# A change to a kernel

A Trainium2 kernel in raw Bass. Each change is traced through the code before it is run; then its result is given, and at the end why.

## The inputs

From the reference program:

~~~python
D_MODEL = 1024
BATCH = 1
SEQ = 2048
DEPTH = 1
DEC_BATCH = 8
DEC_SEQ = 4
PAST_LEN = 8192
PAGE_SIZE = 128
HEAD_DIM = 64
MIX_WIDTH = D_MODEL
ATTN_SCALE = HEAD_DIM ** -0.5
H_A = MIX_WIDTH // 4 // HEAD_DIM
HKV_A = H_A // 2
WIN_A = 128
H_C = MIX_WIDTH // 4 // HEAD_DIM
HKV_C = H_C
C_BRANCHES = ((128, 1), (512, 4), (2048, 16))
WIN_C_MAX = 2048
D_INNER_B = MIX_WIDTH // 2
SSM_HEAD_DIM = 64
H_B = D_INNER_B // SSM_HEAD_DIM
SSM_GROUPS = 2
D_STATE = 128
CONV_K = 4
CONV_DIM = D_INNER_B + 2 * SSM_GROUPS * D_STATE
SSD_CHUNK = 128
D_FF = 4 * D_MODEL
NUM_BUCKETS = 32
REL_MAX_DIST = 2048
BLOCK = 128
EPS = 1e-6
IN_SPLITS = (H_A * HEAD_DIM, HKV_A * HEAD_DIM, HKV_A * HEAD_DIM,
             H_C * HEAD_DIM, HKV_C * HEAD_DIM, HKV_C * HEAD_DIM,
             D_INNER_B, CONV_DIM, H_B)
IN_COLS = sum(IN_SPLITS)
kernel_name = "hymba_swa_ssd_dilated_decoder_step"
~~~

The reference program's inputs, by name, type and shape:

~~~text
x_prompt: float32 [1, 2048, 1024]
x_sample: float32 [8, 4, 1024]
cache_a_k: float32 [1, 8, 128, 2, 64]
cache_a_v: float32 [1, 8, 128, 2, 64]
cache_c_k: float32 [1, 8, 2048, 4, 64]
cache_c_v: float32 [1, 8, 2048, 4, 64]
state_ssm: float32 [1, 8, 8, 64, 128]
state_conv: float32 [1, 8, 3, 1024]
norm_mix_g: float32 [1, 1024]
w_in: float32 [1, 1024, 2824]
a_q_norm_g: float32 [1, 64]
a_k_norm_g: float32 [1, 64]
a_sinks: float32 [1, 4]
c_q_norm_g: float32 [1, 64]
c_k_norm_g: float32 [1, 64]
rel_bias: float32 [32, 8]
conv_w: float32 [1, 4, 1024]
conv_b: float32 [1, 1024]
dt_bias: float32 [1, 8]
a_log: float32 [1, 8]
d_skip: float32 [1, 8]
ssm_norm_g: float32 [1, 512]
w_out: float32 [1, 1024, 1024]
norm_mlp_g: float32 [1, 1024]
w_up: float32 [1, 1024, 4096]
w_down: float32 [1, 4096, 1024]
~~~

## The kernel

This version passes the check below. Parts that the changes do not touch are left out, as marked.

~~~python
from contextlib import ExitStack
import collections
import itertools
import math
import numpy as np
import concourse.bass as bass
from concourse import mybir
from concourse.alu_op_type import AluOpType as ALU
ACT = mybir.ActivationFunctionType
AX = mybir.AxisListType
F32 = mybir.dt.float32
F16 = mybir.dt.float16
BF16 = mybir.dt.bfloat16
P = 128
D = 1024
KT = D // P
SEQ, DEC_N, DEC_T = 2048, 8, 4
NS = DEC_N * DEC_T
TOK = SEQ + NS
NT = SEQ // P
HD = 64
STATE = 128
HB = 8
# ... lines 24 to 26 left out
TC = QKV + HB
# ... lines 28 to 36 left out
class Alloc:
    def __init__(self, nc, ctx, stage, before=None):
        self.nc, self.ctx, self.stage, self.before = nc, ctx, stage, before
        self.own = []
        if before is not None:
            ctx.callback(before.release)
    def sb(self, name, shape, dt=F32):
        return self.ctx.enter_context(self.nc.sbuf_tensor(f"{self.stage}_{name}", shape, dt))
    def ps(self, name, shape, dt=F32):
        return self.ctx.enter_context(self.nc.psum_tensor(f"{self.stage}_{name}", shape, dt))
# ... lines 47 to 51 left out
    def clear_last(self, pool):
        nums = sorted(s.num for s in self.before.own) if self.before is not None else []
        while nums:
            n = 1
            while n < len(nums) and nums[n] == nums[0] + n:
                n += 1
            pool.sem_clear(range(nums[0], nums[0] + n))
            nums = nums[n:]
    def release(self):
        for s in self.own:
            self.nc.release_semaphore(s)
def known_at_least(n, least):
    return not isinstance(n, int) or n >= least
def spread(ap, shape):
    return ap.unsqueeze(len(ap.shape)).to_broadcast(shape)
# ... lines 67 to 75 stand in the diff
        z_raw = a.sb("z_raw", [P, 2, 8, P])
# ... lines 77 to 83 stand in the diff
        ss = a.sb("ss", [P, 2, 4])
        rr = a.sb("rr", [P, 2, 4])
        hss = a.sb("hss", [P, 2, 14])
        hrr = a.sb("hrr", [P, 2, 14])
        raw_s = a.sb("raw_s", [P, KT, DEC_N, 7])
        col_s = a.sb("col_s", [P, 12, NS])
        ident = a.sb("ident", [P, P])
        g_mix = a.sb("g_mix", [P, KT])
        cw = a.sb("cw", [P, KT, 4])
        cb = a.sb("cb", [P, KT])
        g_head = a.sb("g_head", [P, 14, HD])
        eps = a.sb("eps", [P, 1])
        table = a.sb("table", [33, 8])
        hot = a.sb("hot", [33, 3 * LINE])
        line = a.sb("line", [P, 2, 4, LINE])
        conv_was = a.sb("conv_was", [P, KT, DEC_N, 3])
        conv_is = a.sb("conv_is", [P, KT, DEC_N, 3])
# ... lines 101 to 105 left out
        w_in, x_in, z_in, z_out, u_out, tok_out = (
            a.sems("w_in", RW), [a.sems(f"x_in{i}", 4) for i in range(2)], a.sems("z_in", 2), a.sems("z_out", 2), a.sems("u_out", 2), a.sems("tok_out", RT))
# ... lines 108 to 165 left out
        for kind, n, j, q in units:
# ... lines 167 to 177 left out
            elif kind == "z":
                take_bank(("col", j), col_taken)
# ... lines 180 to 183 left out
        u_no = {n: i for i, n in enumerate(n for n in range(NBK) if n != SMP)}
        tiles_before = {n: sum(BLOCKS[i][1] for i in range(n)) for n in range(NBK)}
        def u_of(n, part, k, w):
            return u_s[:, part, k, 0:w] if n == SMP else u[:, u_no[n] % 2, part, k, 0:w]
        def cols(q):
            return (512 * q, min(512, TC - 512 * q))
        with nc.Block() as block:
            @block.sync
            def _(sp):
                def load_x(n):
                    row, tiles, nt = BLOCKS[n]
# ... lines 195 to 199 left out
                    if k >= RW:
                        sp.wait_ge(wl_ready, k - RW + 1)
                    sp.dma_start(w_raw[:, k % RW, 0:QKV], w_src[:, k, 0:QKV]).then_inc(w_in[k % RW], 16)
                    sp.dma_start(w_raw[:, k % RW, QKV:TC], w_src[:, k, QKV + ZX:]).then_inc(w_in[k % RW], 16)
                def load_z(c):
                    if c >= 2:
                        sp.wait_ge(zl_ready, c - 1)
                    sp.dma_start(z_raw[:, c % 2, :, :], w_src[:, :, QKV + c * P:QKV + (c + 1) * P]).then_inc(z_in[c % 2], 16)
                def store_z(c):
                    sp.wait_ge(zl_ready, c + 1)
                    sp.dma_start(io["kept_w"][72 + c, :, :], z_w[:, c % 2, :, :, :].rearrange("p k i c -> p (k i c)")).then_inc(z_out[c % 2], 16)
                def store_u(n):
# ... lines 212 to 218 stand in the diff
                    sp.wait_ge(tok_ready, t + 1)
                    sp.dma_start(io["tok"][row + j * P:row + j * P + nt, :], tok[0:nt, t % RT, :]).then_inc(tok_out[t % RT], 16)
                def store_line(kind):
                    sp.wait_ge(line_dve, 2 * kind + 2)
                    sp.wait_ge(line_act, 2 * kind + 2)
                    sp.dma_start(io["lines"][kind * 4:kind * 4 + 4, :, :].rearrange("h p l -> p h l"), line[:, kind % 2, :, :]).then_inc(lines_out, 16)
                sp.dma_start(hot[:, :], io["hot"]).then_inc(hot_in, 16)
                sp.wait_ge(made, 1)
                sp.dma_start(table[0:32, :], io["rel_bias"]).then_inc(hot_in, 16)
                load_x(0)
                sp.dma_start(ident[:, :], io["ident"]).then_inc(first_in, 16)
                sp.dma_start(g_mix[:, :], io["norm_mix_g"]).then_inc(first_in, 16)
# ... lines 231 to 236 left out
                sp.dma_start(cb[:, :], io["conv_b"]).then_inc(const_in, 16)
                sp.dma_start(cw[:, :, :], io["conv_w"]).then_inc(const_in, 16)
# ... lines 239 to 241 left out
                load_z(1)
                store_line(0)
                store_line(1)
                last_tile = None
                for kind, n, j, q in units:
                    if kind == "prod" and q == 0:
                        if last_tile is None:
                            store_tok(0, 0)
                            store_tok(0, 1)
                        else:
                            store_tok(*last_tile)
                        last_tile = (n, j)
# ... lines 254 to 260 stand in the diff
                        if j + 2 < 12:
                            load_z(j + 2)
                        if j in (3, 4):
                            store_line(j - 1)
                store_tok(*last_tile)
                sp.wait_ge(conv_kept, 1)
                sp.dma_start(io["s_conv"], conv_is[:, :, :, :]).then_inc(conv_out, 16)
                sp.wait_ge(silu_done, 1)
                sp.dma_start(io["zs"].rearrange("(k p) t -> p k t", p=P)[:, :, SEQ:TOK], col_s[:, 0:4, :]).then_inc(col_out, 16)
                sp.dma_start(io["xc"].rearrange("(k p) t -> p k t", p=P)[:, :, SEQ:TOK], col_s[:, 4:12, :]).then_inc(col_out, 16)
                sp.wait_ge(conv_out, 16)
                sp.wait_ge(col_out, 32)
# ... lines 273 to 279 stand in the diff
            def _(pool):
                a.clear_last(pool)
                pool.memset(table[:, :], 1.0).then_inc(made, 1)
                pool.memset(eps[:, :], EPS).then_inc(made, 1)
                pool.wait_ge(const_in, 16 * N_CONST)
                for i, (h0, nh, scale) in enumerate(((0, 4, HD ** -0.5), (4, 2, 1.0), (6, 4, HD ** -0.5), (10, 4, 1.0))):
                    pool.tensor_scalar(g_head[:, h0:h0 + nh, :], g_row[:, i, :].unsqueeze(1).to_broadcast([P, nh, HD]), scale, None, ALU.mult).then_inc(g_ready, 1)
                pool.wait_ge(conv_in, 16)
                pool.tensor_copy(raw_s[:, :, :, 0:3].rearrange("p k n t -> p (k n) t"), conv_was[:, :, :, :].rearrange("p k n t -> p (k n) t")).then_inc(conv_set, 1)
                pool.wait_ge(g_ready, 4)
                for (n, j), t in tile_no.items():
                    nt = BLOCKS[n][2]
                    pool.wait_ge(head_scaled, t + 1)
# ... lines 293 to 298 left out
            def _(act):
                act.wait_ge(made, 2)
                act.preload_act_table_set("natural_log_exp_and_others")
                def rms(n):
                    _, tiles, nt = BLOCKS[n]
                    for j in range(tiles):
                        t = tiles_before[n] + j
                        act.wait_ge(x_in[n % 2][j], 16 * sum(1 for i in range(n % 2, n + 1, 2) if BLOCKS[i][1] > j))
# ... lines 307 to 313 left out
                def turn(n, k):
                    i = turn_no[n, k]
                    w = BLOCKS[n][1] * BLOCKS[n][2]
                    act.wait_ge(turn_done, i + 1)
                    if n != SMP and u_no[n] >= 2 and k == 0:
                        act.wait_ge(u_out[u_no[n] % 2], 32)
                    act.activation(u_of(n, 0, k, w), turned[i % NTURN][:, 0:w], ACT.Copy, scale=g_mix[:, k:k + 1]).then_inc(uh_ready, 1)
                def take(n, j, q):
                    t = tile_no[n, j]
                    nt = BLOCKS[n][2]
# ... lines 324 to 329 left out
                def heads(n, j):
                    t = tile_no[n, j]
                    nt = BLOCKS[n][2]
# ... lines 333 to 345 left out
                def col(c):
                    bank, _ = order["col", c]
# ... lines 348 to 354 left out
                for kind, n, j, q in units:
# ... lines 356 to 374 left out
                    elif kind == "prod":
                        take(n, j, q)
                        if q == 0 and last_z is not None:
                            col(last_z)
# ... lines 379 to 385 left out
                    elif kind == "silu":
                        col(last_z)
# ... lines 388 to 391 left out
            def _(dve):
                def norm(n):
                    _, tiles, nt = BLOCKS[n]
# ... lines 395 to 397 left out
                def turn(n, k):
                    i = turn_no[n, k]
                    w = BLOCKS[n][1] * BLOCKS[n][2]
# ... lines 401 to 406 left out
                def head_sums(n, j):
                    t = tile_no[n, j]
                    nt = BLOCKS[n][2]
# ... lines 410 to 417 left out
                def head_scale(n, j):
                    t = tile_no[n, j]
                    nt = BLOCKS[n][2]
# ... lines 421 to 428 left out
                def conv(c):
# ... lines 430 to 436 left out
                    dve.tensor_scalar(dst, src[3], cw[:, k, 3:4], cb[:, k:k + 1], ALU.mult, ALU.add).then_inc(tap, 1)
                    for i in range(2):
                        dve.wait_ge(tap, 3 * k + i + 1)
                        dve.scalar_tensor_tensor(dst, src[i], cw[:, k, i:i + 1], dst, ALU.mult, ALU.add).then_inc(tap, 1)
                    dve.wait_ge(tap, 3 * k + 3)
                    dve.scalar_tensor_tensor(dst, src[2], cw[:, k, 2:3], dst, ALU.mult, ALU.add).then_inc(conv_done, 1)
# ... lines 443 to 478 left out
            def _(pe):
                def turn(n, k):
                    i = turn_no[n, k]
                    _, tiles, nt = BLOCKS[n]
# ... lines 483 to 489 left out
                def thrice(bank, n, j, k, q):
                    nt = BLOCKS[n][2]
                    c0, w = cols(q)
                    rows = slice(j * nt, (j + 1) * nt)
                    hi, lo = (u_of(n, part, k, BLOCKS[n][1] * nt)[:, rows] for part in range(2))
# ... lines 495 to 515 left out
                def z(c):
                    free(pe, "col", c)
                    pe.wait_ge(zl_ready, c + 1)
                    bank = order["col", c][0]
# ... lines 520 to 524 left out
                for kind, n, j, q in units:
# ... lines 526 to 531 left out
                                  start=True, stop=True).then_inc(line_done, 1)
                    elif kind == "turn":
                        if n == j == 0:
                            pe.wait_ge(first_in, 32)
                        turn(n, j)
                    elif kind == "pair":
                        pair()
                    elif kind == "prod":
                        one(n, j, q)
                        if q == 0 and last_z is not None:
                            z(last_z)
                            last_z = None
                    elif kind == "z":
# ... lines 545 to 550 stand in the diff
    return bass.AP(t.tensor, kind * 4 * P * LINE + offset, aps)
def settle(nc, io, before):
    with ExitStack() as ctx:
        a = Alloc(nc, ctx, "settle", before)
        with nc.Block() as block:
# ... lines 556 to 561 stand in the diff
BW = 544
HF = 8
NDENSE, NSPARSE = 2, 6
# ... lines 565 to 570 stand in the diff
            staged = early.enter_context(nc.sbuf_tensor("core_staged", [P, RW, 10 * P], F32))
        w_raw = [staged[:, i, 0:8 * P].rearrange("p (k c) -> p k c", c=P) for i in range(RW)]
        piece = a.sb("piece", [P, 10 * P])
        with ExitStack() as early:
            soft = early.enter_context(nc.sbuf_tensor("core_soft", [P, 10 * P], F32))
        halves = a.sb("halves", [P, 2, 10 * P], F16)
        x = a.sb("x", [P, XR, 5, P])
        ident = a.sb("ident", [P, P])
        ident_w = a.sb("ident_w", [P, P])
        ones = a.sb("ones", [P, 256])
        g = a.sb("g", [P, KT])
        eps = a.sb("eps", [P, 1])
        sink = a.sb("sink", [P, 4])
# ... lines 584 to 599 left out
        qk_t = a.sb("qk_t", [P, RK, 2, 4, P], F16)
        v_hi = a.sb("v_hi", [P, RV, 4, HD + 1], F16)
        v_lo = a.sb("v_lo", [P, RV, 4, HD + 1], F16)
        p = a.sb("p", [P, 4, 2 * P])
        p_hi = a.sb("p_hi", [P, 8, P], F16)
        p_lo = a.sb("p_lo", [P, 8, P], F16)
# ... lines 606 to 615 left out
        dt_bias = a.sb("dt_bias", [P, HB])
        rate = a.sb("rate", [P, HB])
        with ExitStack() as early:
            dt_all = early.enter_context(nc.sbuf_tensor("core_dt_all", [P, 4, NT + 1, HB], F32))
        pt = a.sb("pt", [P, 2, 16, NS], F16)
        dt_x, dt_e, dt_y, dt_l = (dt_all[:, i, :, :] for i in range(4))
        small = a.sb("small", [P, 5, NT + 1, HB])
# ... lines 623 to 628 left out
        dec = a.sb("dec", [P, HB, P])
        grown = a.sb("grown", [P, HB, P])
# ... lines 631 to 634 left out
        m_hi = a.sb("m_hi", [P, 4, P], F16)
        m_lo = a.sb("m_lo", [P, 4, P], F16)
# ... lines 637 to 647 left out
        qs = a.sb("qs", [P, 2, 7, NS], F16)
        vn = a.sb("vn", [NS, 2, 384], F16)
        pnt = a.sb("pnt", [NS, 2, 2, P], F16)
        so = a.sb("so", [P, 4, NS])
        so_hi = a.sb("so_hi", [P, 4, NS], F16)
        so_lo = a.sb("so_lo", [P, 4, NS], F16)
# ... lines 654 to 679 left out
        j_f = a.sb("j_f", [P, 4, 4])
        j_hi = a.sb("j_hi", [P, 4, P], F16)
        j_lo = a.sb("j_lo", [P, 4, P], F16)
        js_in, j_step, j_exp, j_ready, j_turned, jh_ready, jl_ready, j_out = (
            a.sem(s) for s in ("js_in", "j_step", "j_exp", "j_ready", "j_turned", "jh_ready", "jl_ready", "j_out"))
        J_STEPS = 12
        held = [(staged[:, :, :].rearrange("p i c -> p (i c)"), 0, 5), (js[:, :, :].rearrange("p k c -> p (k c)")[:, 0:1024], 5, 2),
                (jt[:, :, :].rearrange("p k c -> p (k c)"), 7, 1)]
        state_s = [tile[:, 512 * k:512 * k + 512] for tile, _, many in held for k in range(many)]
        picked_s = [tile[0:NS, 4 * k:4 * k + 4, :].rearrange("p h t -> p (h t)") for tile in (dec, grown) for k in range(2)]
        ss_in, ss_pe, ss_act, ss_dve, ss_pool, ss_out = (a.sem(s) for s in ("ss_in", "ss_pe", "ss_act", "ss_dve", "ss_pool", "ss_out"))
        SX_PE, SB_PE, SCB_PE, SD_PE, SY_PE, SG_PE, SH_PE = 1, 2, 3, 4, 5, 7, (6, 8, 9, 10)
        SB_ACT, SGROWN, SDEC, SSQ, SLOG, SRMS, SHI = 1, 2, 3, 4, 5, 6, 7
# ... lines 693 to 719 stand in the diff
            a.sem(s) for s in ("col_done", "col_taken", "tap", "conv_done", "silu_done", "conv_out", "halo_set"))
        mix_of = [io[s].rearrange("(k p) t -> p k t", p=P) for s in ("mix_hi", "mix_lo")]
        tiles_of = io["xc"].rearrange("(k p) t -> p k t", p=P)
        z_of = io["zs"].rearrange("(k p) t -> p k t", p=P)
        ssm_of = [io[s][256:768, :].rearrange("(k p) t -> p k t", p=P) for s in ("mix_hi", "mix_lo")]
        def start(b):
            return PIECES[b][0][0]
        def width(b):
            return sum(w for _, w in PIECES[b])
        def pieces(b):
            return [(i, s - start(b), w) for i, (s, w) in enumerate(PIECES[b])]
        def tiles_of_block(b):
            out = []
# ... lines 733 to 758 left out
        def plan():
# ... lines 760 to 776 left out
            for n in range(4):
                for i in range(12):
                    for half in range(2):
                        yield "col", n, i, half
# ... lines 781 to 791 left out
            for b in range(NB):
# ... lines 793 to 814 left out
                for q in range(4):
                    for f in range(HF):
                        yield "up", b, HF * q + f, 0
# ... lines 818 to 844 left out
        for kind, b, i, k in units:
            if kind in ("out", "up", "down") or kind == "col" and k == 0:
                slot_of[kind, b, i] = len(slot_at)
                slot_at.append((kind, b, i))
            if kind == "col" and k == 0:
                bank = counts["dense"] % NDENSE
                bank_of["col", b, i] = dense[bank]
                counts["dense"] += 1
                claim(("col", b, i), f"dense{bank}", col_taken, 12 * b + i + 1)
# ... lines 854 to 933 left out
        raw_no = {q: n for n, q in enumerate(q for q in range(len(slot_at)) if slot_at[q][0] != "col" and slot_at[q][1] == 0)}
        def raw(q):
            return q in raw_no
        def home(q):
            kind, b, i = slot_at[q]
            return {"out": i, "up": 8 + i, "down": 40 + i, "col": 72 + (4 + i if i < 8 else i - 8)}[kind]
        def raw_src(q):
# ... lines 941 to 945 left out
            rows, c = (i // KT) * HF * P, i % KT
            return io["w_down"][rows:rows + HF * P, c * P:(c + 1) * P].rearrange("(k p) c -> p k c", p=P)
# ... lines 948 to 965 left out
        with nc.Block() as block:
            @block.sync
            def _(sp):
# ... lines 969 to 986 left out
                def load_pu(n):
                    if n >= 2:
                        sp.wait_ge(col_done, 12 * (n - 1))
                    for part in range(2):
                        sp.dma_start(pu[:, n % 2, part, :, 0:512], io["u"][part, :, :, 512 * n:512 * n + 512]).then_inc(pu_in[n % 2], 16)
                def store_col(n, batch):
# ... lines 993 to 995 left out
                    sp.dma_start(dst[:, :, 512 * n:512 * n + 512], col[:, e % 2, :, :]).then_inc(col_out[e % 2], 16)
# ... lines 997 to 1059 left out
                def load_sampled():
                    sp.dma_start(xbc[:, 1, :, 0:NS], tiles_of[:, :, SEQ:TOK]).then_inc(ss_in, 16)
                    sp.dma_start(zs[:, 1, :, 0:NS], z_of[:, :, SEQ:TOK]).then_inc(ss_in, 16)
                    for tile, first, many in held:
                        sp.dma_start(tile.rearrange("p (n c) -> p n c", c=512), io["state_ssm"][:, first:first + many, :]).then_inc(ss_in, 16)
                def store_scanned():
                    for tile, rows, ready in ((m_hi, ssm_of[0], (ss_act, SHI)), (m_lo, ssm_of[1], (ss_dve, SLO))):
                        sp.wait_ge(*ready)
                        sp.dma_start(rows[:, :, SEQ:TOK], tile[:, :, 0:NS]).then_inc(ss_out, 16)
# ... lines 1069 to 1071 left out
                def load_rows(c):
# ... lines 1073 to 1079 left out
                    rows = decay_of[HB * c:HB * c + HB, :].rearrange("h t -> (h t)")
# ... lines 1081 to 1102 left out
                def load_stok():
                    sp.wait_ge(lo_split, N_RAW)
                    sp.dma_start(piece[0:NS, :], io["tok"][SEQ:TOK, 0:QKV]).then_inc(smp_in, 16)
# ... lines 1106 to 1117 left out
                def load_biases():
                    sp.wait_ge(piece_lo, 16)
                    for kind in range(4):
                        t_step = LINE - 1 if kind < 2 else 0
                        for hh in range(4):
                            rows = slice(NS * hh, NS * hh + NS)
                            near = hh * P * LINE
                            sp.dma_start(b_old[rows, kind, :], lines_at(io, kind, near + P - 1, [[0, DEC_N], [t_step, DEC_T], [1, P]])).then_inc(smp_in, 16)
                            sp.dma_start(b_new[rows, kind, :], lines_at(io, kind, near + 2 * P - 1, [[0, DEC_N], [LINE - 1, DEC_T], [1, DEC_T]])).then_inc(smp_in, 16)
# ... lines 1127 to 1136 left out
                def store_sampled():
                    for tile, dst, ready in ((so_hi, io["mix_hi"], (smp_copied, COPY_O)), (so_lo, io["mix_lo"], (smp_step, LOW_O))):
                        sp.wait_ge(*ready)
                        for s in range(2):
                            sp.dma_start(dst[P * s:P * s + P, SEQ:TOK].rearrange("(q d) t -> d q t", d=HD), tile[HD * s:HD * s + HD, 0:2, :]).then_inc(smp_out, 16)
                        sp.dma_start(dst[768:1024, SEQ:TOK].rearrange("(j p) t -> p j t", p=P), tile[:, 2:4, :]).then_inc(smp_out, 16)
                def give(kind, b, i):
                    sp.wait_ge(y_act if i % 2 else y_dve, y_taken[kind, b, i])
                    if kind == "y":
                        s = start(b)
                        n = y_count[b, i]
                        sp.dma_start(io["y"][s:s + 512, i * P:(i + 1) * P].rearrange("(t p) c -> p t c", p=P), yt[:, n % 2, :, :]).then_inc(y_out[n % 2], 16)
                    else:
                        sp.dma_start(io["y"][SEQ:TOK, i * 512:(i + 1) * 512], yt_s[:, :]).then_inc(ys_out, 16)
# ... lines 1151 to 1180 left out
                        load_keys((b + 1) // 2, (b + 1) % 2)
                    elif kind == "split" and b == 15:
                        load_biases()
                    elif kind == "sx" and b == 1:
                        load_values(0, 0)
                    elif kind == "split" and b < 31:
                        load_values((b - 15) // 2, (b - 15) % 2)
                    elif kind == "se":
                        store_sampled()
                y_taken = {}
                seen = collections.Counter()
                for kind, b, i, _ in units:
                    if kind in ("y", "tail"):
# ... lines 1194 to 1200 stand in the diff
                sp.dma_start(cb[:, :], io["conv_b"]).then_inc(taps_in, 16)
                load_bias(3)
                load_qkv(1)
                fetch(1)
                sp.dma_start(dt_bias[:, :], io["dt_bias"].partition_broadcast(P)).then_inc(dt_in, 16)
                sp.dma_start(rate[:, :], io["a_log"].partition_broadcast(P)).then_inc(dt_in, 16)
                sp.dma_start(upper[:, :], io["upper"]).then_inc(dt_in, 16)
                sp.dma_start(dt_x[:, 0:NT, :], io["tok"][0:SEQ, QKV:TC].rearrange("(c p) h -> p c h", p=P)).then_inc(dt_in, 16)
                sp.wait_ge(ss_pool, SZERO)
                sp.dma_start(dt_x[0:NS, NT, :], io["tok"][SEQ:TOK, QKV:TC]).then_inc(dt_in, 16)
                for dst, src in ((upper_s, "upper_s"), (same_s, "same_s"), (of_seq, "of_seq")):
                    sp.dma_start(dst[:, :], io[src]).then_inc(dt_in, 16)
                sp.dma_start(sink[:, :], io["a_sinks"].partition_broadcast(P)).then_inc(const_in, 16)
                sp.dma_start(d_skip[:, :], io["d_skip"]).then_inc(const_in, 16)
                sp.dma_start(g_ssm[:, :], io["ssm_norm_g"]).then_inc(const_in, 16)
# ... lines 1216 to 1222 stand in the diff
                    if n:
                        finish(units[n - 1])
                    if n and units[n - 1][0:2] == ("turn", 2):
                        load_scanned()
                    if n and units[n - 1][0:2] == ("turn", 3):
                        load_mix(0)
                    if kind in ("out", "up", "down") or kind == "col" and k == 0:
                        upto = min(slot_of[kind, b, i] + R, len(slot_at))
                        while fetched < upto:
                            fetch(fetched)
                            fetched += 1
                    if kind == "col" and i == k == 0 and 1 <= b <= 2:
                        load_pu(b + 1)
# ... lines 1236 to 1250 left out
                    elif kind == "col" and (b, i, k) == (2, 0, 1):
# ... lines 1252 to 1273 left out
            def _(pool):
# ... lines 1275 to 1281 left out
                pool.memset(conv_raw[:, :, 0:3], 0.0).then_inc(halo_set, 1)
                pool.wait_ge(taps_in, 32)
                pool.tensor_scalar(cw_last[:, :], cw[:, :, 3], 1.0 / WS, None, ALU.mult).then_inc(halo_set, 1)
# ... lines 1285 to 1306 left out
                def sampled_scan(part):
# ... lines 1308 to 1314 left out
                    elif part == 1:
                        pool.wait_ge(ss_dve, SSKIP)
                        pool.tensor_tensor(y[:, :, 0:NS], y[:, :, 0:NS], zs[:, 1, :, 0:NS], ALU.mult).then_inc(ss_pool, 1)
                        for n in range(DEC_N):
                            here = state_s[n].rearrange("p (h d) -> p h d", d=HD)
                            pool.tensor_tensor(here, here, spread(decay_s[:, n, :], [P, HB, HD]), ALU.mult).then_inc(ss_pool, 1)
# ... lines 1321 to 1323 left out
                def add_squares(b, i):
# ... lines 1325 to 1328 left out
                    pool.tensor_tensor(ssum[:, 0:w], ssum[:, 0:w], r[:, i % 2, 0:w], ALU.add).then_inc(summed, 1)
# ... lines 1330 to 1341 left out
            def _(act):
# ... lines 1343 to 1349 left out
                def take_col(n, i):
                    bank = bank_of["col", n, i]
                    act.wait_ge(col_done, 12 * n + i + 1)
                    if i < KT:
# ... lines 1354 to 1360 left out
                        act.activation(col[:, e % 2, i % 4, :], bank[:, :], ACT.Identity, bias=cb[:, i:i + 1], scale=cw_last[:, i:i + 1])
                        dst = conv_raw[:, i, 3:515]
                    else:
# ... lines 1364 to 1366 left out
                        dst = col[:, e % 2, i - KT, :]
                    act.activation(dst, bank[:, :], ACT.Copy, scale=1.0 / WS).then_inc(col_taken, 1)
                def silu(n, batch):
# ... lines 1370 to 1374 left out
                    here = col[:, e % 2, :, :]
                    act.activation(here, here, ACT.Silu).then_inc(silu_done, 1)
                    act.preload_act_table_set("natural_log_exp_and_others")
                def out(b, i):
                    for q, off, w in pieces(b):
# ... lines 1380 to 1389 left out
                        if i == 0:
# ... lines 1391 to 1393 left out
                            dst = ssum
# ... lines 1395 to 1399 left out
                def norm(b):
                    for q, off, w in pieces(b):
                        n = order["sum", b, 0, q]
                        act.wait_ge(total_done, n + 1)
                        act.activation(rs[:, off:off + w], bank_of["sum", b, 0, q][:, 0:w], ACT.Ln, bias=eps[:, :], scale=1.0 / D).then_inc(total_log, 1)
                    act.wait_ge(total_log, order["sum", b, 0, len(PIECES[b]) - 1] + 1)
                    w = width(b)
                    act.activation(rs[:, 0:w], rs[:, 0:w], ACT.Exp, scale=-0.5).then_inc(rs_ready, 1)
                    for i in range(KT):
                        act.wait_ge(un_ready, KT * b + i + 1)
                        act.activation(u[:, 0, i, 0:w], r2[:, i % 2, 0:w], ACT.Copy).then_inc(uh_ready, 1)
                def up(b, f):
                    for q, off, w in pieces(b):
# ... lines 1413 to 1418 left out
                        act.activation(r_hi[:, f % HF, off:off + w], r[:, n % 2, 0:w], ACT.Square).then_inc(rh_ready, 1)
                def take(kind, b, i):
                    bank = bank_of[kind, b, i, 0]
                    y_at(act, kind, b, i)
                    if kind == "y":
                        act.activation(yt[:, y_count[b, i] % 2, :, :].rearrange("p t c -> p (t c)"), bank[:, :], ACT.Copy).then_inc(y_act, 1)
# ... lines 1425 to 1451 left out
                def dt(part):
# ... lines 1453 to 1461 left out
                    act.activation(small[:, DECAY, 0:NT, :], spare[5][:, 128:256].rearrange("p (c h) -> p c h", h=HB), ACT.Exp)
                    act.activation(decay_s[:, :, :], spare[5][:, 400:464].rearrange("p (c h) -> p c h", h=HB), ACT.Exp).then_inc(dt_act, 1)
                    act.wait_ge(dt_step, 13)
                    act.activation(dt_e[:, :, :], dt_e[:, :, :], ACT.Exp).then_inc(dt_act, 1)
                    act.activation(dt_x[:, 0:NT, :], spare[5][:, 256:384].rearrange("p (c h) -> p c h", h=HB), ACT.Copy).then_inc(dt_act, 1)
                def sampled_scan(part):
                    if part == 0:
# ... lines 1469 to 1471 left out
                        act.activation(grown[:, :, 0:NS], spare[3][:, 0:HB * NS].rearrange("p (h t) -> p h t", t=NS), ACT.Exp).then_inc(ss_act, 1)
# ... lines 1473 to 1543 left out
                for kind, b, i, k in units:
# ... lines 1545 to 1549 left out
                    elif kind == "col" and k:
# ... lines 1551 to 1574 left out
            def _(dve):
# ... lines 1576 to 1581 left out
                def norm(b):
                    w = width(b)
                    dve.wait_ge(rs_ready, b + 1)
                    def low(i):
                        dve.wait_ge(uh_ready, KT * b + i + 1)
                        dve.tensor_tensor(u[:, 1, i, 0:w], r2[:, i % 2, 0:w], u[:, 0, i, 0:w], ALU.subtract).then_inc(ul_ready, 1)
                    for i in range(KT):
                        if b or i >= 2:
                            dve.wait_ge(ul_ready, KT * b + i - 1)
                        dve.scalar_tensor_tensor(r2[:, i % 2, 0:w], h[:, i, 0:w], g[:, i:i + 1], rs[:, 0:w], ALU.mult, ALU.mult).then_inc(un_ready, 1)
# ... lines 1592 to 1594 left out
                def up(b, f):
                    for q, off, w in pieces(b):
# ... lines 1597 to 1600 left out
                        dve.tensor_tensor(r2[:, n % 2, 0:w], r[:, n % 2, 0:w], r[:, n % 2, 0:w], ALU.mult).then_inc(r2_ready, 1)
                        dve.wait_ge(rh_ready, n + 1)
                        dve.wait_ge(r2_ready, n + 1)
                        dve.tensor_tensor(r_lo[:, f % HF, off:off + w], r2[:, n % 2, 0:w], r_hi[:, f % HF, off:off + w], ALU.subtract).then_inc(rl_ready, 1)
# ... lines 1605 to 1612 left out
                def take(kind, b, i):
                    bank = bank_of[kind, b, i, 0]
                    y_at(dve, kind, b, i)
                    if kind == "y":
                        dve.tensor_copy(yt[:, y_count[b, i] % 2, :, :].rearrange("p t c -> p (t c)"), bank[:, :]).then_inc(y_dve, 1)
# ... lines 1618 to 1668 left out
                def dt(part):
                    shape = [P, NT + 1, HB]
# ... lines 1671 to 1674 left out
                    if part == 0:
# ... lines 1676 to 1687 left out
                        then(dve.tensor_tensor(a_seq[:, :, :], spread(of_seq[:, :], [NS, DEC_N, HB]),
                                               small[0:NS, A_, NT, :].unsqueeze(1).to_broadcast([NS, DEC_N, HB]), ALU.mult))
# ... lines 1690 to 1692 left out
                    then(dve.tensor_scalar(small[:, NACUM, 0:NT, :], spare[5][:, 0:128].rearrange("p (c h) -> p c h", h=HB), -1.0, None, ALU.mult))
                    then(dve.tensor_scalar(small[0:NS, NACUM, NT, :], spare[5][0:NS, 384:392], -1.0, None, ALU.mult))
                    then(dve.tensor_tensor(dt_e[:, 0:NT, :], spare[5][:, 128:256].rearrange("p (c h) -> p c h", h=HB), small[:, NACUM, 0:NT, :], ALU.add))
# ... lines 1696 to 1698 left out
                def conv(n, i):
# ... lines 1700 to 1704 left out
                    dst = col[:, e % 2, i % 4, :]
                    for j in range(3):
                        if j:
                            dve.wait_ge(tap, 3 * t + j)
                        dve.scalar_tensor_tensor(dst, conv_raw[:, i, j:j + 512], cw[:, i, j:j + 1], dst, ALU.mult, ALU.add).then_inc(tap, 1)
                    dve.wait_ge(tap, 3 * t + 3)
                    kept_halo = conv_raw[:, i, 0:3] if n < 3 else halo[:, i, :]
                    dve.tensor_copy(kept_halo, conv_raw[:, i, 512:515]).then_inc(conv_done, 1)
                def sampled_scan(part):
                    if part == 0:
                        dve.wait_ge(ss_pe, SX_PE)
                        xv = spare[0][0:NS, :].rearrange("p (h d) -> p h d", d=HD)
                        dve.tensor_tensor(xdt[0:NS, :].rearrange("p (h d) -> p h d", d=HD), xv, spread(small[0:NS, DT, NT, :], [NS, HB, HD]), ALU.mult)
                        dve.tensor_tensor(xte[0:NS, :].rearrange("p (h d) -> p h d", d=HD), xv, spread(small[0:NS, DT_END, NT, :], [NS, HB, HD]),
                                          ALU.mult).then_inc(ss_dve, 1)
                        dve.wait_ge(ss_pe, SCB_PE)
                        dve.tensor_tensor(cb_low[0:NS, :, 0:NS], spare[2][0:NS, 0:2 * NS].rearrange("p (a t) -> p a t", t=NS),
                                          upper_s[:, :].unsqueeze(1).to_broadcast([NS, 2, NS]), ALU.mult).then_inc(ss_dve, 1)
                        dve.wait_ge(ss_act, SGROWN)
                        for hh in range(HB):
# ... lines 1725 to 1743 left out
                    if pair < 4:
                        for n in (2 * pair, 2 * pair + 1):
                            last = dve.tensor_scalar(picked_s[n % 4], xte[0:NS, :], of_seq[:, n:n + 1], None, ALU.mult)
# ... lines 1747 to 1761 left out
                def scan_1(c):
# ... lines 1763 to 1767 left out
                    dve.tensor_tensor(xdt[:, :].rearrange("p (h d) -> p h d", d=HD), xv, spread(small[:, DT, c, :], [P, HB, HD]), ALU.mult)
                    dve.tensor_tensor(xte[:, :].rearrange("p (h d) -> p h d", d=HD), xv, spread(small[:, DT_END, c, :], [P, HB, HD]),
# ... lines 1770 to 1774 left out
                    for hh in range(HB):
# ... lines 1776 to 1785 left out
                    dve.tensor_tensor(state[:, 1 - c % 2, :].rearrange("p (h d) -> p h d", d=HD), state[:, c % 2, :].rearrange("p (h d) -> p h d", d=HD),
                                      spread(small[:, DECAY, c, :], [P, HB, HD]), ALU.mult).then_inc(faded, 1)
# ... lines 1788 to 1833 left out
                def softmax(part):
# ... lines 1835 to 1839 left out
                    if part == 0:
                        dve.wait_ge(smp_in, 16 * 35)
                        for kind in range(4):
                            last = dve.tensor_tensor(b_all[:, kind, :].rearrange("p (n t) -> p n t", t=DEC_T),
                                                     b_new[:, kind, :].unsqueeze(1).to_broadcast([P, DEC_N, DEC_T]),
# ... lines 1845 to 1869 left out
                def sampled(kind, n, j):
# ... lines 1871 to 1912 left out
                    elif kind == "se":
                        dve.wait_ge(smp_turned, SUM_V)
                        dve.wait_ge(smp_taken, 4 * DEC_N)
# ... lines 1916 to 1927 left out
                for kind, b, i, k in units:
# ... lines 1929 to 1933 left out
                    elif kind == "col" and k and i < KT:
# ... lines 1935 to 1958 left out
            def _(pe):
                def begin(kind, b, i, q):
                    free(pe, kind, b, i, q)
                    return bank_of[kind, b, i, q]
                def weights(kind, b, i):
                    q = slot_of[kind, b, i]
                    if raw(q):
                        pe.wait_ge(lo_split, raw_no[q] + 1)
                    else:
                        pe.wait_ge(ring_in[q % R], 16 * loads(q))
                    return ring[:, q % R, :, :, :]
                def thrice(bank, w, k, hi, lo, first, last):
                    for j, (part, s) in enumerate(((0, hi), (0, lo), (1, hi))):
                        ins = pe.matmul(bank, w[:, k, part, :], s, start=first and j == 0, stop=last and j == 2, skip_group_check=True)
                    return ins
# ... lines 1974 to 1981 stand in the diff
                    if half:
                        last.then_inc(col_done, 1)
                def out(b, i):
                    if i == 0:
                        pe.wait_ge(made, 6)
                        pe.wait_ge(mix_in, 32 * (b + 3))
                    n = KT * b + i
                    here = [KT * bb + ii for bb in range(b + 1) for ii in range(KT) if KT * bb + ii <= n and (KT * bb + ii) % XR == n % XR]
                    pe.wait_ge(x_in[n % XR], 16 * sum(2 if j // KT == NB - 1 else 1 for j in here))
                    w_s = weights("out", b, i)
                    for q, off, w in pieces(b):
                        bank = begin("out", b, i, q)
# ... lines 1994 to 1998 left out
                def total(b):
                    for q, off, w in pieces(b):
                        bank = begin("sum", b, 0, q)
                        pe.wait_ge(summed, (KT - 1) * (b + 1))
                        pe.matmul(bank[:, 0:w], ones[:, 0:P], ssum[:, off:off + w], start=True, stop=True).then_inc(total_done, 1)
# ... lines 2004 to 2023 left out
                def down(b, i):
                    w_s = weights("down", b, i)
                    for q, off, w in pieces(b):
                        bank = begin("down", b, i, q)
                        for j in range(HF):
                            if i % KT == 0:
                                pe.wait_ge(rl_ready, order["up", b, HF * (i // KT) + j, q] + 1)
                            last = thrice(bank[:, 0:w], w_s, j, r_hi[:, j, off:off + w], r_lo[:, j, off:off + w], j == 0, j == HF - 1)
# ... lines 2032 to 2038 left out
                def tail(b, half):
                    bank = begin("tail", b, half, 0)
                    pe.wait_ge(down_added, order["down", b, 3 * KT + 4 * half + 3, len(PIECES[b]) - 1] + 1)
                    for kk in range(4):
                        last = pe.transpose(bank[0:NS, kk * P:(kk + 1) * P], h[:, 4 * half + kk, 512:BW], ident[:, :])
# ... lines 2044 to 2102 left out
                def dt(part):
# ... lines 2104 to 2111 left out
                    pe.matmul(spare[5][0:NS, 384:392], upper_s[:, :], small[0:NS, A_, NT, :], start=True, stop=True)
                    pe.matmul(spare[5][0:NS, 392:400], same_s[:, :], small[0:NS, A_, NT, :], start=True, stop=True)
                    pe.matmul(spare[5][:, 400:464], ones[0:NS, 0:P], a_seq[:, :, :], start=True, stop=True).then_inc(dt_sum, 1)
                def sampled_scan(part):
                    if part == 0:
# ... lines 2117 to 2130 left out
                        for hh in range(HB):
                            last = pe.matmul(spare[3][:, hh * NS:hh * NS + NS], small[0:NS, A_, NT, hh:hh + 1].to_broadcast([NS, P]), upper_s[:, :],
                                             start=True, stop=True)
                        last.then_inc(ss_pe, 1)
                    elif part == 1:
# ... lines 2136 to 2138 left out
                        for hh in range(HB):
# ... lines 2140 to 2143 left out
                            for n in range(DEC_N):
                                now = slice(n * DEC_T, (n + 1) * DEC_T)
                                last = pe.matmul(spare[5][rows, at + n * DEC_T:at + (n + 1) * DEC_T], state_s[n][:, hh * HD:(hh + 1) * HD], grown[:, hh, now],
                                                 start=False, stop=n == DEC_N - 1, skip_group_check=True)
# ... lines 2148 to 2179 left out
                def scan_2(c):
# ... lines 2181 to 2186 left out
                    for hh in range(HB):
# ... lines 2188 to 2204 left out
                def both(out, left, right, first=True, last=True):
                    for m, (l, q) in enumerate(((0, 0), (0, 1), (1, 0))):
                        ins = pe.matmul(out, left(l), right(q), start=first and m == 0, stop=last and m == 2, skip_group_check=True)
                    return ins
                def sampled(kind, n, j):
# ... lines 2210 to 2236 left out
                    elif kind == "sx" and n == 0:
                        free(pe, "SN")
                        for q in range(2):
                            for s in range(2):
                                rows = slice(HD * s, HD * s + HD)
                                for m, (left, right, hh) in enumerate(((q, 4, q + 2 * s), (2 + q, 5 + q, 2 * q + s))):
                                    last = both(spare[s][NS * hh:NS * hh + NS, m * NS:(m + 1) * NS], lambda l: qs[rows, l, left, :], lambda l: qs[rows, l, right, :])
                        last.then_inc(smp_turned, 1)
                        pe.wait_ge(smp_taken, 2 * DEC_N)
# ... lines 2246 to 2285 left out
                for kind, b, i, k in units:
                    if kind == "col":
# ... lines 2288 to 2313 left out
def build(nc, io):
    io["u"] = nc.dram_tensor("scratch_u", (2, P, KT, SEQ), F16).ap()
    io["kept_w"] = nc.dram_tensor("scratch_kept_w", (84, P, 8 * 2 * P), F16).ap()
# ... lines 2317 to 2324 left out
def constants():
# ... lines 2326 to 2339 left out
    out["upper_s"] = (same & (t[:, None] <= t[None, :])).astype(np.float32)
    out["same_s"] = same.astype(np.float32)
    out["of_seq"] = (t[:, None] // DEC_T == np.arange(DEC_N)[None, :]).astype(np.float32)
    return out
def shaped_inputs(i):
# ... lines 2345 to 2360 left out
    out["state_ssm"] = c(i["state_ssm"][0].transpose(3, 0, 1, 2).reshape(STATE, DEC_N, 512))
# ... lines 2362 to 2368 left out
    out["a_v"] = c(av.reshape(DEC_N, WIN, P))
    out["c_kt"] = c(np.concatenate([ck[:, b] for b in blocks], axis=1).transpose(0, 3, 2, 1))
    out["c_v"] = c(np.stack([cv[:, b].reshape(DEC_N, WIN, 256) for b in blocks], axis=2).reshape(DEC_N, WIN, 9 * 256))
    return out
OUTS = {"y": (TOK, D), "tok": (TOK, TC), "p_conv": (P, KT, 3), "s_conv": (P, KT, DEC_N, 3), "p_ssm": (STATE, 512), "s_ssm": (STATE, DEC_N, 512)}
SCRATCH = {"zs": ((512, TOK), F32), "xc": ((D, TOK), F32), "mix_hi": ((D, TOK), F16), "mix_lo": ((D, TOK), F16),
           "lines": ((16, P, LINE), F32), "sums": ((4, SEQ, OROW), F32)}
def kernel(**inputs):
# ... lines 2377 to 2380 left out
    io = {k: nc.dram_tensor(f"in_{k}", v.shape, mybir.dt.from_np(v.dtype), kind="ExternalInput").ap() for k, v in arrays.items()}
    for k, shape in OUTS.items():
        io[k] = nc.dram_tensor(f"out_{k}", shape, F32, kind="ExternalOutput").ap()
    for k, (shape, dt) in SCRATCH.items():
        io[k] = nc.dram_tensor(f"scratch_{k}", shape, dt).ap()
# ... lines 2386 to 2392 left out
    last, prompt, sample = slice(SEQ - WIN, SEQ), slice(0, SEQ), slice(SEQ, TOK)
    p_conv = got["p_conv"].transpose(2, 1, 0).reshape(1, 1, 3, D)
    s_conv = got["s_conv"].transpose(2, 3, 1, 0).reshape(1, DEC_N, 3, D)
    p_ssm = got["p_ssm"].T.reshape(1, 1, HB, HD, STATE)
    s_ssm = got["s_ssm"].transpose(1, 2, 0).reshape(1, DEC_N, HB, HD, STATE)
    c = np.ascontiguousarray
    return (c(y[:SEQ])[None], c(y[SEQ:]).reshape(DEC_N, DEC_T, D),
            heads(ak, last, 1, WIN), heads(av, last, 1, WIN), heads(ck, prompt, 1, SEQ), heads(cv, prompt, 1, SEQ), c(p_ssm), c(p_conv),
            heads(ak, sample, DEC_N, DEC_T), heads(av, sample, DEC_N, DEC_T), heads(ck, sample, DEC_N, DEC_T), heads(cv, sample, DEC_N, DEC_T),
            c(s_ssm), c(s_conv))
~~~

## The check

Each version is built for the chip and then run in the instruction-level simulator with its race detector on. The run must end, and the outputs must be finite and agree with the reference within bounds. A version can fail by a data race, a semaphore race, a deadlock, NaN or inf, wrong values, a read of memory that it has not written, or a refusal by the build. The simulator fills memory that was never written with NaN and refuses most reads of bytes that still belong to an earlier tile.

## Change 1, to the kernel above

~~~diff
--- before.py
+++ after.py
@@ -67,9 +67,10 @@
 def tokens(nc, io, before):
     with ExitStack() as ctx:
         a = Alloc(nc, ctx, "tok", before)
-        BLOCKS = ((0, 4, P), (SEQ, 1, NS), (512, 4, P), (1024, 4, P), (1536, 4, P))
+        BLOCKS = ((1024, 4, P), (SEQ, 1, NS), (1536, 4, P), (0, 4, P), (512, 4, P))
         NBK, SMP = len(BLOCKS), 1
         NTURN, NPROD, RW, RT = 2, 6, 4, 4
+        u = a.sb("u", [P, 2, 2, KT, BW], F16)
         w_raw = a.sb("w_raw", [P, RW, TC])
         w_hi = a.sb("w_hi", [P, KT, TC], F16)
         w_lo = a.sb("w_lo", [P, KT, TC], F16)
@@ -77,7 +78,6 @@
         z_w = a.sb("z_w", [P, 2, 8, 2, P], F16)
         x = a.sb("x", [P, 2, 4, D])
         junk = a.sb("junk", [P, D], BF16)
-        u = a.sb("u", [P, 2, 2, KT, 512], F16)
         u_s = a.sb("u_s", [P, 2, KT, NS], F16)
         tok = a.sb("tok", [P, RT, TC])
         sq = a.sb("sq", [P, 14, HD])
@@ -212,7 +212,7 @@
                     sp.wait_ge(ul_ready, turn_no[n, KT - 1] + 1)
                     s = BLOCKS[n][0]
                     for part in range(2):
-                        sp.dma_start(io["u"][part, :, :, s:s + 512], u[:, u_no[n] % 2, part, :, :]).then_inc(u_out[u_no[n] % 2], 16)
+                        sp.dma_start(io["u"][part, :, :, s:s + 512], u[:, u_no[n] % 2, part, :, 0:512]).then_inc(u_out[u_no[n] % 2], 16)
                 def store_tok(n, j):
                     t = tile_no[n, j]
                     row, _, nt = BLOCKS[n]
@@ -254,7 +254,7 @@
                     elif kind == "turn" and n and j == KT - 1:
                         if n + 2 < NBK:
                             load_x(n + 2)
-                        if n != SMP:
+                        if n != SMP and u_no[n] < 2:
                             store_u(n)
                     elif kind == "z":
                         store_z(j)
@@ -273,7 +273,7 @@
                 sp.wait_ge(lines_out, 64)
                 for i in range(2):
                     sp.wait_ge(z_out[i], 16 * 6)
-                    sp.wait_ge(u_out[i], 32 * 2)
+                    sp.wait_ge(u_out[i], 32)
                 for i in range(RT):
                     sp.wait_ge(tok_out[i], 16 * len(range(i, 17, RT)))
             @block.gpsimd
@@ -545,6 +545,7 @@
                         last_z = j
                     elif kind == "silu":
                         z(last_z)
+    a.left = u
     return a
 def lines_at(io, kind, offset, aps):
     t = io["lines"]
@@ -556,6 +557,7 @@
             @block.gpsimd
             def _(pool):
                 a.clear_last(pool)
+    a.left = before.left
     return a
 PIECES = (((0, 512),), ((512, 512),), ((1024, 512),), ((1536, 256), (1792, 288)))
 NB = len(PIECES)
@@ -565,6 +567,28 @@
 def core(nc, io, before):
     with ExitStack() as ctx:
         a = Alloc(nc, ctx, "core", before)
+        with ExitStack() as early:
+            early.enter_context(nc.sbuf_tensor("core_pu", [P, 2, 2, KT, BW], F16))
+            pu = before.left
+            conv_raw = early.enter_context(nc.sbuf_tensor("core_conv_raw", [P, KT, 515], F32))
+            col = early.enter_context(nc.sbuf_tensor("core_col", [P, 2, 4, 512], F32))
+            cw = early.enter_context(nc.sbuf_tensor("core_cw", [P, KT, 4], F32))
+            cb = early.enter_context(nc.sbuf_tensor("core_cb", [P, KT], F32))
+            cw_last = early.enter_context(nc.sbuf_tensor("core_cw_last", [P, KT], F32))
+            upper_s = early.enter_context(nc.sbuf_tensor("core_upper_s", [NS, NS], F32))
+            same_s = early.enter_context(nc.sbuf_tensor("core_same_s", [NS, NS], F32))
+            of_seq = early.enter_context(nc.sbuf_tensor("core_of_seq", [NS, DEC_N], F32))
+            a_seq = early.enter_context(nc.sbuf_tensor("core_a_seq", [NS, DEC_N, HB], F32))
+            decay_s = early.enter_context(nc.sbuf_tensor("core_decay_s", [P, DEC_N, HB], F32))
+        u = a.sb("u", [P, 2, KT, BW], F16)
+        h = a.sb("h", [P, KT, BW])
+        r = a.sb("r", [P, 2, BW])
+        r2 = a.sb("r2", [P, 2, BW])
+        r_hi = a.sb("r_hi", [P, HF, BW], F16)
+        r_lo = a.sb("r_lo", [P, HF, BW], F16)
+        ssum = a.sb("ssum", [P, BW])
+        rs = a.sb("rs", [P, BW])
+        yt = a.sb("yt", [P, 2, 4, P])
         R, RW, AHEAD, XR = 5, 2, 2, 3
         ring = a.sb("ring", [P, R, 8, 2, P], F16)
         with ExitStack() as early:
@@ -693,27 +717,6 @@
         SX_DVE, SLOW, SSEG, SMIX, SSKIP, SM, SLO, SPICK, SADD = 1, 2, 3, 4, 5, 11, 14, (6, 7, 9, 12), (8, 10, 13, 15)
         SZERO, SC_POOL, SGATE, SFADE = 1, 2, 3, 3
         SS_ALL = 16 * 5
-        with ExitStack() as early:
-            pu = early.enter_context(nc.sbuf_tensor("core_pu", [P, 2, 2, KT, BW], F16))
-            conv_raw = early.enter_context(nc.sbuf_tensor("core_conv_raw", [P, KT, 515], F32))
-            col = early.enter_context(nc.sbuf_tensor("core_col", [P, 2, 4, 512], F32))
-            cw = early.enter_context(nc.sbuf_tensor("core_cw", [P, KT, 4], F32))
-            cb = early.enter_context(nc.sbuf_tensor("core_cb", [P, KT], F32))
-            cw_last = early.enter_context(nc.sbuf_tensor("core_cw_last", [P, KT], F32))
-            upper_s = early.enter_context(nc.sbuf_tensor("core_upper_s", [NS, NS], F32))
-            same_s = early.enter_context(nc.sbuf_tensor("core_same_s", [NS, NS], F32))
-            of_seq = early.enter_context(nc.sbuf_tensor("core_of_seq", [NS, DEC_N], F32))
-            a_seq = early.enter_context(nc.sbuf_tensor("core_a_seq", [NS, DEC_N, HB], F32))
-            decay_s = early.enter_context(nc.sbuf_tensor("core_decay_s", [P, DEC_N, HB], F32))
-        u = a.sb("u", [P, 2, KT, BW], F16)
-        h = a.sb("h", [P, KT, BW])
-        r = a.sb("r", [P, 2, BW])
-        r2 = a.sb("r2", [P, 2, BW])
-        r_hi = a.sb("r_hi", [P, HF, BW], F16)
-        r_lo = a.sb("r_lo", [P, HF, BW], F16)
-        ssum = a.sb("ssum", [P, BW])
-        rs = a.sb("rs", [P, BW])
-        yt = a.sb("yt", [P, 2, 4, P])
         yt_s = y[0:NS, :, :].rearrange("p k c -> p (k c)")
         pu_in, col_out = a.sems("pu_in", 2), a.sems("col_out", 2)
         col_done, col_taken, tap, conv_done, silu_done, conv_out, halo_set = (
@@ -1194,7 +1197,6 @@
                         seen[i % 2] += 1
                         y_taken[kind, b, i] = seen[i % 2]
                 fetch(0)
-                load_pu(0)
                 sp.dma_start(ident[:, :], io["ident"]).then_inc(ident_in, 16)
                 load_qkv(0)
                 sp.dma_start(cw[:, :, :], io["conv_w"]).then_inc(taps_in, 16)
@@ -1216,7 +1218,6 @@
                 sp.dma_start(g[:, :], io["norm_mlp_g"]).then_inc(const_in, 16)
                 load_bias(1)
                 load_bias(2)
-                load_pu(1)
                 fetched, next_qkv = 2, 2
                 for n, unit in enumerate(units):
                     kind, b, i, k = unit
@@ -1974,8 +1975,8 @@
                 def channels(n, i, half):
                     if half == 0:
                         free(pe, "col", n, i)
-                        if i == 0:
-                            pe.wait_ge(pu_in[n % 2], 32 * (n // 2 + 1))
+                        if i == 0 and n >= 2:
+                            pe.wait_ge(pu_in[n % 2], 32)
                     w_s = weights("col", n, i)
                     for kk in range(4 * half, 4 * half + 4):
                         last = thrice(bank_of["col", n, i][:, :], w_s, kk, pu[:, n % 2, 0, kk, 0:512], pu[:, n % 2, 1, kk, 0:512], kk == 0, kk == KT - 1)
~~~

### Trace

1. The diff, in order.
 - `BLOCKS` is reordered to rows 1024, SEQ (sample), 1536, 0, 512.
 - `u` in `tokens` moves to the front and widens from 512 to BW.
 - `store_u` slices `0:512`.
 - `store_u(n)` is limited to `u_no[n] < 2`, and the final `u_out` wait drops from 64 to 32.
 - `a.left = u` is added in `tokens`, and `a.left = before.left` in `settle`.
 - In `core` the `pu`/`conv_raw`/`col`/... group and its overlay `u`, `h`, ..., `yt` move to the front, and `pu` becomes `before.left`.
 - `load_pu(0)` and `load_pu(1)` are removed.
 - The PE wait on `pu_in` applies only for n >= 2, with value 32.

2. Block order. `u_no` skips SMP = 1, so n=0→0, n=2→1, n=3→2, n=4→3. The slots are `u_no % 2`: n=0 (row 1024) slot 0, n=2 (row 1536) slot 1, n=3 (row 0) slot 0, n=4 (row 512) slot 1. At the end slot 0 holds rows 0..511 and slot 1 holds rows 512..1023. `core` reads `pu[:, n % 2, ...]` for n=0 and n=1, whose columns start at 0 and 512. The contents match.

3. Does any count depend on the row order? `(SEQ, 1, NS)` stays at index 1 and every other entry keeps `(4, P)`. `tiles_before`, `turn_no`, `tile_no` and the `x_in` formula use tiles and indices only, so 17 tiles remain and `len(range(i, 17, RT))` holds. Printed DRAM addresses use `row` or `BLOCKS[n][0]`. The z units feed sample columns (`col_s`, `SEQ:TOK`), which do not move.

4. Stores of `u`. The printed branch has `kind == "turn" and n and j == KT - 1`, so n=0 is not stored there; its store must stand in left-out lines (239 to 241 are unseen). The old final wait of 64 on each slot needs two stores per slot, n=0 and n=3 for slot 0, so that store exists. The new code stores n=0 (slot 0) and n=2 (slot 1), 32 each. The final waits of 32 are met exactly. Rows 1024 and 1536 land in `io["u"]`, which are the ones `load_pu(2)` and `load_pu(3)` read at `512 * n`.

5. Overwrite in `tokens`. For n=3, k=0, ACT waits `u_out[0] >= 32`, the complete store of n=0; n=4 waits `u_out[1] >= 32`, the store of n=2. Both semaphores top out at 32, and the Trainium skill (DMA page) says that only the full increment means that all data landed. Each store puts two DMAs of 16 on one semaphore, and the full total of 32 is waited for. No later store adds to it, so no partial count is confused.

6. Who holds the address? `tok_u` is now the first SBUF tensor of `tokens`, [P,2,2,8,544] F16: 2*2*8*544*2 = 34816 bytes. `core_pu` has the same shape and is the first of `core`. `settle` allocates no SBUF. Both stages leave through ExitStack, so both start from the same base. The lines of `build` that chain the stages are left out; `settle` passing `left` on fits tokens, settle, core. A `settle` called after `core` would find no `left`, but that line cannot be seen.

7. Is the handle of a released tensor usable? The passing code builds `pu`, `conv_raw` and `staged` in `early` and uses them after release, with `u` and `h` laid over the bytes of `pu`, and it ran. Here slots 0 and 1 were written and are read through one handle, `tok_u`. The written region is `0:w` with w = 512 for every k and both parts. PE reads `0:512`. Columns 512..543 are never read through `pu`.

8. Could anything in `core` write these bytes before PE reads them? Offsets from the base: core `u` is 2*8*544*2 = 17408, `h` is 8*544*4 = 17408, together exactly 34816. So `u` covers slot 0 and `h` slot 1, as before the change relative to `pu`. The early writes, `pool.memset(conv_raw[:, :, 0:3]` and the loads of `cw`, `cb` and `of_seq`, go at 34816 and above. `norm` and the additions into `h` kept their place after the column phase; their relation to PE's reads is unchanged.

9. The moved group is no longer last, so does it spill into `ring`? Early group: 34816 + 16480 (`conv_raw`) + 16384 (`col`) + 128 + 32 + 32 + 128 + 128 + 32 + 256 + 256 = 68672. Overlay: 17408 + 17408 + 4352 + 4352 + 8704 + 8704 + 2176 + 2176 + 4096 = 69376. The group ends 704 bytes inside the overlay; every size is a multiple of 32, so padding adds nothing. `decay_s` at 68416..68672 still lies under `yt`, which begins at 65280, exactly as before. The peak of `core` does not change.

10. Space in `tokens`. The growth is 2*2*8*32*2 = 2048 bytes. QKV = 1280 and TC = 1288. The four TC-sized buffers take 82432, `u` 34816, `x` 32768, the z buffers 16384, `junk` 2048, `u_s` 1024, `sq` and `g_head` 7168, `raw_s` and `col_s` 3328, the small ones near 2600. `hot` and `line` take 44*LINE, about 16.9 KB if LINE is 384 (its definition is left out). That is near 199500 of about 212992; `g_row` and lines 101 to 105 are unseen, so the total cannot be closed, but about 12 KB remain.

11. First PE reads without a semaphore. `channels(0, 0, 0)` and `channels(1, 0, 0)` now wait only on their weights and bank. The writers of the slots are ACT and DVE in the `tokens` block. Their final products in that block already wait for them, and SP, ACT, DVE and PE enter `core`'s block only after two block ends. The passing code relies on the same boundary for reusing SBUF under new names. The Trainium skill does not describe that boundary.

12. Reloads. At col b=1, i=k=0, SP runs `load_pu(2)`: it waits `col_done >= 12`, all n=0 columns finished by PE, then writes slot 0 and adds 32 to `pu_in[0]`. At b=2, `load_pu(3)` waits 24, writes slot 1 and brings `pu_in[1]` to 32. PE for n=2 and n=3 waits 32, the full sum of both parts. The old value 32*(n//2+1) = 64 would have hung now; the new one agrees with one load per slot. `load_pu(2)` needs only PE work on n=0, so there is no cycle.

13. Names. `BW` and `HF` are module globals defined below `tokens` but bound before it is called. `HD`, `NS` and `DEC_N` stand above. `yt_s` uses `y`, not moved. A left-out line that rebinds `u`, `h` or `r` cannot be excluded, but no printed one does. Operand dtype and shape are unchanged: F16 moving tiles of 512 columns.

14. Weighing. Slot contents, semaphore totals, address equality and overlay sizes all close. The riskiest access is PE's unguarded read of `pu` slots 0 and 1 in `core`; it is closed by the equal first allocation of 34816 bytes and by the block ends between `tokens` and `core`. Remaining risk sits in the unseen `build` chain and the space in `tokens`. The forecast is that the version passes.

Verdict before the run: it passes the check (chance of passing: 85 in 100).

### Result

The version passed the check. It also gave the right result on a Trainium2 chip.

## Why change 1 passed

A near version read memory that it had not written, or went out of bounds:

~~~text
RuntimeError: Attempt to read data for sbuf tensor core_pu (id: 35) accessed memory that's potentially conflicting with
  - tok_u (line 44, 
~~~

From that version to this one:

~~~diff
--- before.py
+++ after.py
@@ -546,4 +546,5 @@
                     elif kind == "silu":
                         z(last_z)
+    a.left = u
     return a
 def lines_at(io, kind, offset, aps):
@@ -557,4 +558,5 @@
             def _(pool):
                 a.clear_last(pool)
+    a.left = before.left
     return a
 PIECES = (((0, 512),), ((512, 512),), ((1024, 512),), ((1536, 256), (1792, 288)))
@@ -567,5 +569,6 @@
         a = Alloc(nc, ctx, "core", before)
         with ExitStack() as early:
-            pu = early.enter_context(nc.sbuf_tensor("core_pu", [P, 2, 2, KT, BW], F16))
+            early.enter_context(nc.sbuf_tensor("core_pu", [P, 2, 2, KT, BW], F16))
+            pu = before.left
             conv_raw = early.enter_context(nc.sbuf_tensor("core_conv_raw", [P, KT, 515], F32))
             col = early.enter_context(nc.sbuf_tensor("core_col", [P, 2, 4, 512], F32))
~~~

The easiest place to break is PE's read of `pu` in `channels` for n = 0 and 1. `load_pu(0)` and `load_pu(1)` are gone, so nothing in `core` writes those bytes before these reads. They are what `tokens` left in `u`: with the new `BLOCKS`, slot 0 ends with rows 0..511 and slot 1 with rows 512..1023.

The deciding rule comes from the message: the simulator ties bytes to the tensor that wrote them. The near version read them under `core_pu` and was refused as "potentially conflicting with" `tok_u`. That pair also shows that the two tensors overlap.

The lines that differ are `a.left = u`, `a.left = before.left` and `pu = before.left`. With them, the reads go through the writing handle. The `core_pu` allocation, no longer bound to a variable, still reserves the 34816 bytes, so `conv_raw` and the small tensors start above them.

The near version's numbers on a chip were not run. With equal shape and first place in both stages, the same bytes would likely be read, so its fault is likely only the checker's.

For n >= 2, `load_pu` waits `col_done` at 12 and 24, and PE waits `pu_in` at 32, the total of two DMAs of 16. The Trainium skill (DMA page) says that only a full increment means landed data.

The trace in hindsight. The forecast was right. Step 7 decided it, "written and are read through one handle", together with step 6 on equal addresses and step 12 on the reload counts.

One slip: step 10's "about 12 KB remain"; its own figures, near 199500 of about 212992, leave about 13,400 bytes before the unseen tensors.

Step 4 inferred the n = 0 store from the old final wait of 64. Steps 6 and 11 leaned on the left-out `build` for the chain and the two block ends, and step 10 guessed LINE. The result settles that the chain hands `left` on, that `tokens` fits, and that the checker accepts the unguarded first reads.

To carry over. When a stage takes over an earlier stage's SBUF bytes instead of reloading them, check three things: that it reads through the writing handle, that its own allocation reserves the same address, and that each slot's last contents and reload counts match the new reader.
